# A change to a kernel

A Trainium2 kernel in raw Bass. Each change is traced through the code before it is run; then its result is given, and at the end why.

## The inputs

From the reference program:

~~~python
D_MODEL = 1024
BATCH = 1
SEQ = 1024
DEPTH = 1
RWKV_HEADS = 8
RWKV_HEAD_DIM = 64
RWKV_WIDTH = RWKV_HEADS * RWKV_HEAD_DIM
DECAY_LORA = 64
AAA_LORA = 64
GATE_LORA = 128
RWKV_COLS = 3 * RWKV_WIDTH + DECAY_LORA + AAA_LORA + GATE_LORA
GN_EPS = 64e-5
CONV_WIDTH = 512
CONV_GROUPS = 8
CONV_K = 31
CONV_COLS = 2 * CONV_WIDTH
GATE_COLS = 2 * D_MODEL
IN_COLS = RWKV_COLS + CONV_COLS + GATE_COLS
LN_EPS = 1e-5
RMS_EPS = 1e-6
PEER_HEADS = 8
N_KEYS = 128
N_EXPERTS = N_KEYS * N_KEYS
PEER_QDIM = 128
PEER_HALF = PEER_QDIM // 2
PEER_TOPK = 16
PEER_CHUNK = 128
PLE_DIM = 256
kernel_name = 'hybrid_rwkv7_conformer_peer'
_drawn_inputs = setup_inputs
def setup_inputs(seed: int = 0) -> dict:
    key = jax.random.key(seed)
    ks = jax.random.split(key, 32)
    L, D = DEPTH, D_MODEL
    n = lambda k, shape, scale: jax.random.normal(k, shape, jnp.float32) * scale
    gain = lambda k, shape: 1.0 + 0.05 * jax.random.normal(k, shape, jnp.float32)
    return {
        'x': n(ks[0], (BATCH, SEQ, D), 1.0),
        'p': n(ks[1], (DEPTH, BATCH, SEQ, PLE_DIM), 1.0),
        'norm_mix_g': gain(ks[2], (L, D)),
        'w_in': n(ks[3], (L, D, IN_COLS), D ** -0.5),
        'rwkv_mu': jax.random.uniform(ks[4], (L, RWKV_COLS), jnp.float32),
        'rwkv_w0': jax.random.uniform(ks[5], (L, RWKV_WIDTH), jnp.float32, -6.0, 0.0),
        'rwkv_w_up': n(ks[6], (L, DECAY_LORA, RWKV_WIDTH), 0.1),
        'rwkv_a0': n(ks[7], (L, RWKV_WIDTH), 0.5),
        'rwkv_a_up': n(ks[8], (L, AAA_LORA, RWKV_WIDTH), 0.5 * AAA_LORA ** -0.5),
        'rwkv_g_up': n(ks[9], (L, GATE_LORA, RWKV_WIDTH), GATE_LORA ** -0.5),
        'rwkv_k_k': 0.85 + n(ks[10], (L, RWKV_WIDTH), 0.05),
        'rwkv_k_a': gain(ks[11], (L, RWKV_WIDTH)),
        'rwkv_r_k': n(ks[12], (L, RWKV_HEADS, RWKV_HEAD_DIM), 0.1),
        'rwkv_lnx_g': gain(ks[13], (L, RWKV_WIDTH)),
        'rwkv_lnx_b': n(ks[14], (L, RWKV_WIDTH), 0.01),
        'rwkv_w_o': n(ks[15], (L, RWKV_WIDTH, D), RWKV_WIDTH ** -0.5),
        'conv_dw_w': n(ks[16], (L, CONV_K, CONV_WIDTH), CONV_K ** -0.5),
        'conv_dw_b': n(ks[17], (L, CONV_WIDTH), 0.01),
        'conv_ln_g': gain(ks[18], (L, CONV_WIDTH)),
        'conv_ln_b': n(ks[19], (L, CONV_WIDTH), 0.01),
        'conv_w_o': n(ks[20], (L, CONV_WIDTH, D), CONV_WIDTH ** -0.5),
        'w_out': n(ks[21], (L, D, D), D ** -0.5),
        'norm_ffn_g': gain(ks[22], (L, D)),
        'peer_w_q': n(ks[23], (L, D, PEER_HEADS * PEER_QDIM), D ** -0.5),
        'peer_sub_keys': n(ks[24], (L, PEER_HEADS, 2, N_KEYS, PEER_HALF), PEER_HALF ** -0.5),
        'peer_u': n(ks[25], (L, N_EXPERTS, D), D ** -0.5),
        'peer_v': n(ks[26], (L, N_EXPERTS, D), 0.5),
        'ple_w_proj': n(ks[27], (L, PLE_DIM, D), PLE_DIM ** -0.5),
        'ple_norm_g': gain(ks[28], (L, D)),
        'ple_w_gate': n(ks[29], (L, D, D), D ** -0.5),
        'final_norm_g': gain(ks[30], (D,)),
    }
def setup_inputs(seed=0):
    import zlib
    import numpy as np
    out = dict(_drawn_inputs(seed))
    spreads = {}
    factors = {'rwkv_lnx_b': 4.638, 'conv_dw_b': 3.223, 'conv_ln_b': 4.412, 'ple_norm_g': 6.457}
    for name, (base, spread) in spreads.items():
        noise = np.random.default_rng([zlib.crc32(name.encode()), seed]).standard_normal(out[name].shape)
        drawn = base * np.exp(spread * noise) if base else spread * noise
        out[name] = __import__('jax').numpy.asarray(drawn.astype(out[name].dtype))
    for name, factor in factors.items():
        out[name] = (out[name] * factor).astype(out[name].dtype)
    return out
~~~

## The kernel

This version passes the check below. Parts that the changes do not touch are left out, as marked.

~~~python
from contextlib import ExitStack, contextmanager
import numpy as np
import concourse.bass as bass
from concourse import mybir
F32 = mybir.dt.float32
U32 = mybir.dt.uint32
ALU = mybir.AluOpType
ACT = mybir.ActivationFunctionType
AX = mybir.AxisListType
P = 128
D = 1024
T = 1024
KT = D // P
NT = T // P
HALF = 512
# ... lines 16 to 18 left out
PAIRS = RW // P
# ... lines 20 to 25 left out
GATE_TILES = 2 * D // P
# ... lines 27 to 38 left out
COL, _n = {}, 0
for _name, _rows in VECS:
    COL[_name] = _n
# ... lines 42 to 52 left out
def col(tile, i):
    return tile[:, ds(i, 1)]
# ... lines 55 to 57 left out
    def sem(name):
        taken.append(nc.alloc_semaphore(name))
        return taken[-1]
# ... lines 61 to 64 left out
    def __init__(self, eng, sem, turn=0, each=0, start=0):
        self.eng, self.sem, self.turn, self.each, self.start, self.k = eng, sem, turn, each, start, 0
# ... lines 67 to 72 left out
    def wait(self, k=None):
# ... lines 74 to 79 left out
UW, VW, LW, RINGS = 4, 5, 4, 12
TOGETHER, LAST_TOGETHER = 1, 4
KS = TOPK // 2
SLOTS = NSEL
# ... lines 84 to 91 left out
MIX_AT = 66
# ... lines 93 to 97 left out
AHEAD_T, BEHIND_T, LATE_T = 2 * P, 2 * P, 4 * P
BLOCKS = ((AHEAD_T, BEHIND_T), (AHEAD_T + BEHIND_T, LATE_T))
BLOCK_COLS = [slice(first - AHEAD_T, first - AHEAD_T + size) for first, size in BLOCKS]
W_Q_PARTS = (slice(5, KT), slice(0, 2), slice(2, 5))
COL_TILES = RWKV_TILES + 2 * CONV_TILES + GATE_TILES
# ... lines 103 to 108 left out
AHEAD_COLS = sum(IN_GAPS.values()) // GATE_STEPS
GATE_T = P + BEHIND_T
# ... lines 111 to 114 left out
CHUNKS = 2
LOW, HIGH = slice(0, P // 2), slice(P // 2, P)
SUM_ROWS = [((slice(0, P), slice(0, P)),), ((LOW, HIGH), (HIGH, LOW))]
SUMS = [sum(len(r) for r in SUM_ROWS[:h]) for h in range(NH + 1)]
TAIL_AT, TAIL_SPAN, EARLY_TAILS = 4, 20, NT - 1 - LAG
def token_at(k):
# ... lines 121 to 146 stand in the diff
def head_slot(h):
# ... lines 148 to 171 left out
def column(m):
    if m < 2:
        return 3 * PAIRS + m
    if m < RWKV_TILES:
        return m - 2
    if m < RWKV_TILES + 2 * CONV_TILES:
        i, is_input = divmod(m - RWKV_TILES, 2)
        return RWKV_TILES + i + (0 if is_input else CONV_TILES)
    first = RWKV_TILES + 2 * CONV_TILES
    return first + (m - first + KT) % GATE_TILES
def kind(m):
    if m < RWKV_TILES:
        return "z"
    if m < RWKV_TILES + 2 * CONV_TILES:
        return "conv" if (m - RWKV_TILES) % 2 else "conv gate"
    return "gate"
def outputs_until(m):
    return sum(kind(i) in ("z", "conv") for i in range(m))
# ... lines 190 to 196 left out
def stores_until(m):
    return m - sum(kind(i) == "conv gate" for i in range(m))
def behind_tile(i):
# ... lines 200 to 205 stand in the diff
        return 0
# ... lines 207 to 210 left out
def behind_products(s):
    done, total = (sum(behind_weight(i) for i in range(n)) for n in (s, SLOTS))
    first = AHEAD_COLS * GATE_STEPS
    n = len(BEHIND_STEPS) - first
    return range(first + n * done // total, first + n * (done + behind_weight(s)) // total)
def late_room(s):
    if HEAVY[0] <= s < FILLED[0] or FILLED[1] <= s < MIX_AT + 32 or MIX_AT + 38 <= s < MIX_AT + 48:
# ... lines 218 to 224 stand in the diff
        n = min(room, KT - i % KT)
        at_[g] = range(i, i + n)
# ... lines 227 to 234 left out
def late_done(t, s, behind=0):
    return [i // KT for i in LATE.get(t * SLOTS + s - behind, range(0)) if i % KT == KT - 1]
def late_chunks_done(t, s):
    return [2 * i // KT for i in LATE.get(t * SLOTS + s, range(0)) if i % (KT // 2) == KT // 2 - 1]
def product_slot(k):
    return MIX_AT + 8 + k // 2 if k < KT else MIX_AT + 15 + (k - KT) // 2
# ... lines 241 to 249 stand in the diff
        return [s]
    steps = [BEHIND_STEPS[a] for a in behind_products(s)]
    return [i for i, j in steps if j == (GATE_STEPS if kind(behind_tile(i)) == "gate" else KT) - 1]
# ... lines 253 to 261 left out
def trunk(nc, io, dram):
    with ExitStack() as ctx:
        def buf(name, shape, dt=F32):
            return ctx.enter_context(nc.sbuf_tensor(name, shape, dt))
        sem = ctx.enter_context(semaphores(nc))
# ... lines 267 to 269 left out
        vec, cw, pc = buf("e_vec", [P, NVEC]), buf("e_cw", [P, TAPS * CONV_TILES]), buf("e_pc", [P, PAIRS, NC])
        wa_up, g_up = buf("e_wa_up", [P, RW]), buf("e_g_up", [P, RW])
        w_out, w_q = buf("e_w_out", [P, KT, D]), buf("e_w_q", [P, KT, D])
        w_ple, w_proj = w_out, w_q[:, 0:PLE // P, :]
        keys = buf("e_keys", [P, PH, NKEY])
        g_fin = w_q[:, PLE // P, :]
# ... lines 276 to 279 left out
        def part(at_, n, pattern=None, **sizes):
# ... lines 281 to 288 left out
        ring = [flat_zb[:, i * PAIRS * P:(i + 1) * PAIRS * P].rearrange("p (i t) -> p i t", i=PAIRS) for i in range(6)]
# ... lines 290 to 298 left out
        actT, qT = buf("e_actT", [P, KT, P]), buf("e_qT", [P, PH, P])
# ... lines 300 to 313 stand in the diff
        ahead = flat_q[:, 0:KT * AHEAD_T].rearrange("p (k t) -> p k t", k=KT)
        behind = v[:, 1:3, :].rearrange("p a d -> p (a d)").rearrange("p (k t) -> p k t", k=KT)
        late = late_x[:, :, :].rearrange("p a d -> p (a d)").rearrange("p (k t) -> p k t", k=KT)
# ... lines 317 to 323 left out
            return flat_q[:, taken - n:taken]
# ... lines 325 to 335 stand in the diff
        b_sum = a_rstd[:, AHEAD_T:]
        first_gates = [gt, a_rstd]
# ... lines 338 to 341 left out
        st = buf("e_stats", [P, 8])
# ... lines 343 to 358 left out
        pd = psum("e_pd", [P, D])
        acc = psum("e_acc", [P, D])
        ps, pl = psum("e_ps", [P, HALF]), psum("e_pl", [P, LATE_T])
        c = psum("e_c", [P, D])
# ... lines 363 to 384 stand in the diff
        s_rp, s_ra, s_rv = sem("e_rec_step_in_psum"), sem("e_rec_copied"), sem("e_rec_combined")
        s_gin, s_ring = sem("e_mixer_gate_in"), [sem(f"e_mixer_weights_in{i}") for i in range(RINGS)]
        s_wu, s_cg = sem("e_mixer_weights_used"), sem("e_conv_gated")
        s_mean, s_cen, s_ysq = sem("e_y_mean"), sem("e_y_centred"), sem("e_y_squared")
        s_yvar, s_yvinv, s_yrstd = sem("e_y_variance"), sem("e_y_variance_inverted"), sem("e_y_rstd")
        s_ys, s_y = sem("e_y_step"), sem("e_y_ready")
# ... lines 391 to 397 stand in the diff
        s_qps, s_qT, s_sc = sem("e_q_in_psum"), sem("e_qT_ready"), sem("e_scores_in_psum")
        s_head, s_topk = sem("e_head_copied"), sem("e_head_used")
        s_k, s_idx = sem("e_topk_step"), sem("e_indices_ready")
# ... lines 401 to 407 stand in the diff
        s_hhin, s_hh, s_h2 = sem("e_tile_h_in"), sem("e_tile_summed"), sem("e_tile_sum_out")
# ... lines 409 to 413 left out
# ... lines 414 to 438 stand in the diff
                stored(n, RWKV_TILES)
                sp.dma_start(zin, dram["z"][n]).then_inc(s_zin, 16)
            def conv_load(n):
# ... lines 442 to 458 stand in the diff
                if k == RINGS - 1:
# ... lines 460 to 465 stand in the diff
                    sp.wait_ge(s_ctr, n)
# ... lines 467 to 478 stand in the diff
                sp.wait_ge(s_ctr, after)
# ... lines 480 to 493 stand in the diff
                    sp.dma_start(xt, dram["h2"][m]).then_inc(s_tin, 16)
                if m < NT - 1:
                    p_load(m)
            def p_load(m):
# ... lines 498 to 501 left out
                sp.dma_start(pt, io["pT"][m]).then_inc(s_ptin, 16)
            def out_store(m):
# ... lines 504 to 513 stand in the diff
# ... lines 514 to 547 left out
            def block_store(b, m, src, s_stored):
                first, size = BLOCKS[b]
                n = slice(first // P, (first + size) // P)
                if kind(m) == "z":
                    sp.dma_start(dram["z"][n, :, column(m), :].rearrange("n p t -> p n t"), src.rearrange("p (n t) -> p n t", t=P))\
                        .then_inc(s_stored, 16)
                elif kind(m) == "conv":
                    sp.dma_start(dram["hconv"][column(m) - RWKV_TILES, :, PADT + first:PADT + first + size], src).then_inc(s_stored, 16)
                else:
                    if b == 0:
                        n = slice(first // P - 1, (first + size) // P)
                    sp.dma_start(dram["gates"][n, :, column(m) - RWKV_TILES - 2 * CONV_TILES, :].rearrange("n p t -> p n t"),
                                 src.rearrange("p (n t) -> p n t", t=P)).then_inc(s_stored, 16)
            def behind_store(i):
                m, o = behind_tile(i), behind_stores_until(i)
                if kind(m) == "z":
# ... lines 564 to 576 stand in the diff
            for m in range(UW):
                ahead_w(m)
            for x, (first, size) in zip((behind, late), BLOCKS):
# ... lines 580 to 613 left out
            for t in range(NT + LAG + 1):
                for s in range(SLOTS):
                    if t == 0:
# ... lines 617 to 621 left out
                        if s == SLOTS - 1:
# ... lines 623 to 628 stand in the diff
                    for m in late_done(t, s, 2):
                        if kind(m) != "conv gate":
# ... lines 631 to 635 left out
                    if t + 1 < NT:
# ... lines 637 to 646 stand in the diff
# ... lines 647 to 654 left out
        def _(pool):
# ... lines 656 to 695 left out
# ... lines 696 to 707 stand in the diff
                    pool.wait_ge(s_bm, COL_TILES)
            def gather_u(n, j):
# ... lines 710 to 723 stand in the diff
                for s in range(SLOTS):
                    if v_at(t, s):
# ... lines 726 to 732 stand in the diff
        def _(pe):
# ... lines 734 to 834 left out
            def product(lhs, w, kt, h, out):
                for k in range(kt):
                    last = pe.matmul(out[:, h * HALF:(h + 1) * HALF], lhs[:, k, :], w[:, k, h * HALF:(h + 1) * HALF],
# ... lines 838 to 847 stand in the diff
# ... lines 848 to 963 left out
            def tail_turned(m):
# ... lines 965 to 968 left out
                if m:
# ... lines 970 to 976 stand in the diff
# ... lines 977 to 1066 left out
            def behind_product(a):
# ... lines 1068 to 1075 stand in the diff
                        pe.wait_ge(s_bf[i % 2], i // 2)
                    else:
                        pe.wait_ge(s_af[i % 2], COL_TILES // 2)
# ... lines 1079 to 1086 left out
                if j == (GATE_STEPS if gate else KT) - 1:
                    last.then_inc(s_bm, 1)
            def late_product(i):
                m, k = divmod(i, KT)
# ... lines 1091 to 1096 stand in the diff
                if in_half == KT // 2 - 1:
                    last.then_inc(s_lu, 1)
# ... lines 1099 to 1151 left out
        def _(act):
# ... lines 1153 to 1245 left out
            def ahead_out(m):
# ... lines 1247 to 1253 left out
                if kind(m) == "conv gate":
                    if m > RWKV_TILES:
                        act.wait_ge(s_af[1], m // 2)
                    act.activation(a_cg, src, ACT.Sigmoid).then_inc(s_af[m % 2], 1)
                if kind(m) == "gate":
                    g = m - RWKV_TILES - 2 * CONV_TILES
# ... lines 1260 to 1273 stand in the diff
                    act.wait_ge(s_asum, KT)
                if k >= 3:
                    act.wait_ge(s_bsum, k - 2)
                into = a_sq[k % 2] if k else b_sum
# ... lines 1278 to 1321 stand in the diff
            def y_root(n):
                act.wait_ge(s_yvinv, n + 1)
                act.activation(yrstd, yrstd, ACT.Sqrt).then_inc(s_yrstd, 1)
# ... lines 1325 to 1448 left out
                            if kind(behind_tile(i)) != "conv":
# ... lines 1450 to 1474 left out
        def _(dve):
# ... lines 1476 to 1633 left out
            def block_variance():
                dve.wait_ge(s_bsum, KT)
                view = b_sum
                for b, cols in enumerate(BLOCK_COLS):
# ... lines 1638 to 1667 stand in the diff
# ... lines 1668 to 1720 left out
            def front_rstd(n):
                at_ = rstd_at(n)
                if n >= 2:
# ... lines 1724 to 1730 stand in the diff
# ... lines 1731 to 1903 left out
                dve.scalar_tensor_tensor(out=ahead[:, k, :], in0=ahead[:, k, :], scalar=col(vec, COL["mix_g"] + k),
                                         in1=a_rstd[:, 0:AHEAD_T], op0=ALU.mult, op1=ALU.mult).then_inc(s_aT, 1)
            dve.tensor_scalar(omm[:, :], vec[:, COL["mu"]:COL["mu"] + RWKV_TILES], -1.0, 1.0, ALU.mult, ALU.add).then_inc(s_aT, 1)
# ... lines 1907 to 1922 left out
            for t in range(NT + LAG + 1):
                if t < NT:
                    dve.wait_ge(s_c, t + 1)
                for s in range(SLOTS):
# ... lines 1927 to 1948 left out
                    if t == 0 and s:
# ... lines 1950 to 1955 stand in the diff
# ... lines 1956 to 1959 left out
def program(nc, io, out):
    dram = {"z": nc.dram_tensor("shifted_projection", (NT, P, RWKV_TILES, P), F32).ap(),
            "hconv": nc.dram_tensor("conv_input", (CONV_TILES, P, PADT + T), F32).ap(),
            "gates": nc.dram_tensor("mixer_gates", (NT, P, GATE_TILES, P), F32).ap(),
            "h": nc.dram_tensor("h_after_mixer", (NT, P, D), F32).ap(),
            "h2": nc.dram_tensor("h_after_experts", (NT, P, D), F32).ap(),
            "out": out}
    trunk(nc, io, dram)
VEC_INPUTS = dict(mu="rwkv_mu", w0="rwkv_w0", a0="rwkv_a0", k_k="rwkv_k_k", k_a="rwkv_k_a", r_k="rwkv_r_k",
# ... lines 1969 to 1977 left out
    vec = np.concatenate([a[VEC_INPUTS[name]][0].reshape(-1, P) for name, _ in VECS]).T
# ... lines 1979 to 1987 left out
        "w_c": column_tiles(a["conv_w_o"][0]),
        "w_out": row_tiles(a["w_out"][0]),
        "w_q": row_tiles(a["peer_w_q"][0]),
        "w_ple": row_tiles(a["ple_w_gate"][0]),
        "w_proj": row_tiles(a["ple_w_proj"][0]),
# ... lines 1993 to 2003 left out
    arrays, io = {}, {}
# ... lines 2005 to 2007 left out
        io[name] = nc.dram_tensor(f"in_{name}", a.shape, mybir.dt.from_np(a.dtype), kind="ExternalInput").ap()
# ... lines 2009 to 2012 left out
~~~

## The check

Each version is built for the chip and then run in the instruction-level simulator with its race detector on. The run must end, and the outputs must be finite and agree with the reference within bounds. A version can fail by a data race, a semaphore race, a deadlock, NaN or inf, wrong values, a read of memory that it has not written, or a refusal by the build. The simulator fills memory that was never written with NaN and refuses most reads of bytes that still belong to an earlier tile. The race detector takes semaphore waits and drains, with what follows from them, as order. Queue order serves between TensorE's matmuls and transposes, except in the row-tile case below; on another engine it does not order a compute instruction's write after an earlier compute instruction's read, whatever the distance. It also counts as data races, when nothing orders them, two engines on one PSUM bank and 32-partition quadrant, reads included; two matmuls from different row tiles of one tiling mode into one bank and quadrant; and two Pool instructions in which different Q7 cores both read or both write the same 16 partitions, the cores being counted from each operand's start partition. A wait on an engine's compute instruction covers its earlier compute instructions. Most reads of SBUF or PSUM bytes last written under another tensor's name are refused, padding included.

## Change 1, to the kernel above

~~~diff
--- before.py
+++ after.py
@@ -121,26 +121,54 @@
     return (P // LANES) * (k % LANES) + k // LANES
 def strip_of(lane, h):
     return lane ^ (2 * h)
-MORE_AT = 3 * SLOTS + 64
+ROWS = UW + VW + LW + 2
+KEPT_FROM, LAST_AT = 4, 6 * SLOTS + MIX_AT + 30
+KEPT_RING = (0, 1, 2, 3, 4, 5, 9, 10)
+MORE_AT, PARK_AT = 3 * SLOTS + 64, SLOTS - 12
 U_FIRST, V_FIRST = list(range(UW)), list(range(UW, UW + VW - 1))
+V_MORE = V_FIRST + [UW + VW - 1]
 U_LATER = U_FIRST + [UW + VW, UW + VW + 1]
-V_LATER = V_FIRST + [UW + VW - 1, UW + VW + 2, UW + VW + 3]
+V_LATER = V_MORE + [UW + VW + 2, UW + VW + 3]
+LATE_ROWS = list(range(UW + VW, UW + VW + LW))
+GATE_ROW, X_ROW = ROWS - 2, ROWS - 1
+GATES_AT, X_AT = MIX_AT, MIX_AT + 18
+LENT = {GATE_ROW: [(1, SLOTS, SLOTS + GATES_AT - 12), (2, SLOTS + MIX_AT + 40, 2 * SLOTS + GATES_AT - 12),
+                   *((t, (t - 1) * SLOTS + MIX_AT + 40, t * SLOTS + GATES_AT - 12) for t in range(3, NT - 1))],
+        X_ROW: [(1, SLOTS, SLOTS + X_AT - 12), *((t, t * SLOTS + 26, t * SLOTS + X_AT - 12) for t in range(2, NT - 1))]}
+LENT_TO = {GATE_ROW: "v", X_ROW: "v"}
+def lent_now(g, kind):
+    return [i for i in LENT if LENT_TO[i] == kind and any(first <= g < end for _, first, end in LENT[i])]
 def gather_rows():
-    free_from, turns, held = [-1] * (UW + VW + LW), [0] * (UW + VW + LW), [None] * (UW + VW + LW)
-    u_rows, v_rows = [], []
+    free_from, turns, held = [-1] * ROWS, [0] * ROWS, [None] * ROWS
+    u_rows, v_rows, last_use = [], [], {}
     def take(g, among, kind, m, rows):
         i = min(among, key=lambda b: free_from[b])
         turns[i] += 1
         rows.append((i, turns[i], held[i]))
         free_from[i], held[i] = g, (kind, m)
+        for period, first, end in LENT.get(i, ()):
+            if first <= g < end:
+                last_use[i, period] = (kind, m)
     for g in range(NT * SLOTS + V_LAG):
+        if g == LAST_AT:
+            for i in LATE_ROWS:
+                held[i] = ("mixed", NT - 1)
+        for i in LENT:
+            for period, first, _ in LENT[i]:
+                if g == first:
+                    held[i] = ("lent", period)
         if g >= V_LAG:
-            among = V_FIRST if g < MORE_AT else V_LATER if g < NT * SLOTS else V_LATER + U_LATER
+            more = V_FIRST if g < MORE_AT else V_MORE
+            among = more + lent_now(g, "v") if g < LAST_AT else V_LATER if g < NT * SLOTS else V_LATER + U_LATER
             take(g, among, "v", g - V_LAG, v_rows)
+        if g == PARK_AT:
+            parked_after = max(held[i][1] for i in LATE_ROWS) + 1
+            for i in LATE_ROWS:
+                held[i] = None
         if g < NT * SLOTS:
-            take(g, U_FIRST if g < MORE_AT else U_LATER, "u", g, u_rows)
-    return u_rows, v_rows
-U_ROWS, V_ROWS = gather_rows()
+            take(g, U_FIRST + LATE_ROWS if g < PARK_AT else U_FIRST + lent_now(g, "u") if g < LAST_AT else U_LATER, "u", g, u_rows)
+    return u_rows, v_rows, parked_after, last_use
+U_ROWS, V_ROWS, PARKED_AFTER, LAST_USE = gather_rows()
 def v_at(t, s):
     q = t * SLOTS + s - V_LAG
     return divmod(q, NSEL) if 0 <= q < NT * NSEL else None
@@ -200,6 +228,9 @@
     return (i + FIRST_GATE) % COL_TILES
 def behind_stores_until(i):
     return i - sum(kind(behind_tile(j)) == "conv gate" for j in range(i))
+OUTS = 4
+def stored_of(outs, r):
+    return (outs - r + OUTS - 1) // OUTS
 BEHIND_STEPS = [(i, j) for i in range(COL_TILES) for j in range(GATE_STEPS if kind(behind_tile(i)) == "gate" else KT)]
 def behind_weight(s):
     if not BEHIND_AT <= s < BEHIND_END:
@@ -218,7 +249,7 @@
         return 0
     return 2 if 10 <= s < REC_AT or s >= MIX_AT + 48 else 1
 def late_slots():
-    at_, g, i = {}, SLOTS + 2, 0
+    at_, g, i = {}, SLOTS + KT + 3, 0
     first = g
     while i < COL_TILES * KT:
         room = late_room(g % SLOTS) if g >= first else 0
@@ -241,9 +272,14 @@
 def ring_slot(n, k):
     return MIX_AT if k < RINGS else product_slot(k - RINGS)
 def ring_turn(n, k):
-    i = k % RINGS
-    return i, n * (2 if i < 2 * KT - RINGS else 1) + k // RINGS + 1
+    def uses(n):
+        return [j % RINGS for j in range(2 * KT)] if n < KEPT_FROM else list(KEPT_RING)
+    j = k if n < KEPT_FROM else k - KT
+    i = uses(n)[j]
+    return i, sum(uses(m).count(i) for m in range(n)) + uses(n)[:j + 1].count(i)
 def ring_loads_at(n, s):
+    if n >= KEPT_FROM:
+        return list(range(KT, 2 * KT)) if s == MIX_AT else []
     return [k for k in range(2 * KT) if s == ring_slot(n, k)]
 def behind_done(s):
     if s < AHEAD_COLS:
@@ -300,14 +336,16 @@
         mixt = actT
         p_kk, p_nrm = actT[:, 0:PAIRS, :], actT[:, PAIRS:, :]
         csq, cmean, crstd = actT[:, 0:CONV_TILES, :], actT[:, CONV_TILES, :], actT[:, CONV_TILES + 1, :]
-        xin, gt = buf("e_x", [P, D]), buf("e_gt", [P, D])
-        hh = xin
+        x_room, gt = buf("e_x", [P, D + 2]), buf("e_gt", [P, D])
+        xin = x_room[:, 0:D]
+        hh = x_room
         side = buf("e_side", [P, D + 2])
         xt = side[:, 0:D]
         pt = gbc[:, 0, 0:PLE // P, :]
         u = [buf(f"e_u{i}", [P, D]) for i in range(UW)]
         v, late_x = buf("e_v", [P, VW, D]), buf("e_late", [P, LW, D])
-        rows_in = [u[i][:, :] for i in range(UW)] + [v[:, i, :] for i in range(VW)] + [late_x[:, i, :] for i in range(LW)]
+        rows_in = [u[i][:, :] for i in range(UW)] + [v[:, i, :] for i in range(VW)] + [late_x[:, i, :] for i in range(LW)] + [gt[:, :], xin]
+        kept = [late_x[:, m // 2, m % 2 * HALF:(m % 2 + 1) * HALF].rearrange("p (i t) -> p i t", i=PAIRS) for m in range(KT)]
         a_rstd = v[:, 0, :]
         wd = [buf(f"e_wd{i}", [P, QUARTER * WROW]) for i in range(2)]
         flat_q = w_q[:, :, :].rearrange("p k d -> p (k d)")
@@ -325,11 +363,9 @@
         a_zp = [scratch(AHEAD_T + 8)[:, 0:AHEAD_T + 1] for i in range(2)]
         a_dz, a_cg = scratch(AHEAD_T), scratch(AHEAD_T)
         a_zo = [scratch(AHEAD_T) for i in range(2)]
-        b_zs = [side[:, i * 513:i * 513 + BEHIND_T + 1] for i in range(2)]
-        b_zo = [side[:, i * 513 + BEHIND_T + 1:i * 513 + 2 * BEHIND_T + 1] for i in range(2)]
-        b_gate = [side[:, i * 513:i * 513 + GATE_T] for i in range(2)]
+        b_rooms = [side[:, 0:513], side[:, 513:], x_room[:, 0:513], x_room[:, 513:], wd[0][:, 0:513], wd[1][:, 0:513]]
         x_second = [wd[k // (KT // 2)][:, k % (KT // 2) * P:(k % (KT // 2) + 1) * P] for k in range(KT)]
-        l_zs, l_zo = side[:, 0:LATE_T + 1], side[:, LATE_T + 1:2 * LATE_T + 1]
+        l_out = [side[:, i * 513:i * 513 + LATE_T] for i in range(2)]
         omm = buf("e_omm", [P, RWKV_TILES])
         z_last, z_last_b = buf("e_z_last", [P, RWKV_TILES]), buf("e_z_last_b", [P, RWKV_TILES])
         a_sq = [xin, gt]
@@ -363,22 +399,21 @@
         pi = pd[:, :].rearrange("p (b t) -> p b t", b=2)
         score_px, idx_px, coef_px = ps[:, 0:2 * NKEY].rearrange("p (e k) -> p e k", e=2), ps[:, 2 * NKEY:2 * NKEY + P], ps[:, 3 * NKEY:3 * NKEY + P]
         s_const, s_iota = sem("e_constants"), sem("e_iota_then_spread_buffers_made")
-        s_w_q, s_w_tail = [sem(f"e_query_weights_in{i}") for i in range(len(W_Q_PARTS))], sem("e_tail_weights_in")
+        s_w_q = [sem(f"e_query_weights_in{i}") for i in range(len(W_Q_PARTS))]
         s_ident, s_vec, s_up, s_x = sem("e_identity_made"), sem("e_vectors_in"), sem("e_up_weights_in"), [sem(f"e_xT_pair_in{i}") for i in range(KT // 2)]
-        s_asq, s_asum, s_avar, s_arstd = sem("a_x_squared"), sem("a_squares_summed"), sem("a_variance_inverted"), sem("a_rstd_ready")
+        s_asq, s_asum, s_avar, s_arstd = sem("a_x_squared"), sem("a_squares_summed"), sem("a_then_b_variance_inverted"), sem("a_rstd_then_b_rstd_ready_then_second_tile_kept")
         s_adve, s_aT, s_bT = sem("a_vector_step"), sem("a_first_tokens_normed"), sem("b_tokens_normed")
         s_bx, s_bsq, s_bsum = sem("b_xT_in"), sem("b_x_squared"), sem("b_squares_summed")
-        s_bdve, s_bvar, s_brstd = sem("b_vector_step"), sem("b_variance_inverted"), sem("b_rstd_ready")
+        s_bdve = sem("b_vector_step")
         s_lw, s_lu = [sem(f"l_w_in{i}") for i in range(CHUNKS)], sem("l_w_chunk_used")
-        s_lf, s_lo, s_lst = sem("l_psum_free"), sem("l_z_ready"), sem("l_output_stored")
+        s_lf, s_lo, s_lst = sem("l_output_ready"), sem("l_z_scaled"), [sem(f"l_output_stored{i}") for i in range(2)]
         s_aw, s_am = [sem(f"a_w_in{i}") for i in range(UW)], sem("a_column_tile_in_psum")
         s_af, s_adz = [sem(f"a_psum_pair_free{i}") for i in range(2)], sem("a_z_difference")
         s_ao, s_ast = sem("a_output_ready"), [sem(f"a_output_stored{i}") for i in range(2)]
-        s_second = sem("a_second_tile_kept")
         s_zlast = sem("a_last_column_kept")
         s_bw, s_bm = [sem(f"b_w_in{i}") for i in range(BW)], sem("b_column_tile_in_psum")
         s_bf = [sem(f"b_psum_free{i}") for i in range(2)]
-        s_bo, s_bst = sem("b_output_ready"), [sem(f"b_output_stored{i}") for i in range(2)]
+        s_bo, s_bst = sem("b_output_ready"), [sem(f"b_output_stored{i}") for i in range(OUTS)]
         s_zin, s_hc = sem("e_rec_inputs_in"), sem("e_conv_inputs_in")
         s_pp, s_pa, s_pv = sem("e_prep_in_psum"), sem("e_prep_scalar_step"), sem("e_prep_vector_step")
         s_tap, s_cs, s_cv, s_ca = sem("e_conv_tap"), sem("e_conv_sum"), sem("e_conv_normed"), sem("e_conv_scalar_step")
@@ -391,7 +426,7 @@
         s_yg, s_mix = sem("e_y_gated"), sem("e_mixed")
         s_xin = sem("e_x_in")
         s_hps, s_h, s_hout = sem("e_h_in_psum"), sem("e_h_ready"), sem("e_h_out")
-        s_w_out, s_keys = sem("e_out_weights_in"), sem("e_keys_in")
+        s_w_out, s_keys = sem("e_out_weights_then_kept_conv_weights_then_tail_weights_in"), sem("e_keys_in")
         s_fv, s_var, s_rstd = sem("e_h_mean_square"), sem("e_h_variance"), sem("e_h_rstd")
         s_sq = sem("e_h_squared")
         s_ctr, s_cT = sem("e_c_turned"), sem("e_cT_ready")
@@ -401,7 +436,7 @@
         s_sub, s_exp, s_gates = sem("e_score_less_max"), sem("e_exp"), sem("e_gates_step")
         s_fidx, s_itr, s_idxT = sem("e_indices_as_floats"), sem("e_indices_turned"), sem("e_token_indices_ready")
         s_c = sem("e_tile_switched")
-        s_row = [sem(f"e_rows_in{i}") for i in range(UW + VW + LW)]
+        s_row = [sem(f"e_rows_in{i}") for i in range(ROWS)]
         s_dot, s_gelu, s_coef = sem("e_dot"), sem("e_gelu"), sem("e_coef")
         s_cotr, s_coT, s_wd = sem("e_coef_turned"), sem("e_coefT_ready"), sem("e_weights_spread")
         s_vmm = sem("e_v_added")
@@ -414,25 +449,32 @@
         s_out, s_outd = sem("e_out_ready"), sem("e_out_stored")
         block = ctx.enter_context(nc.Block())
         rows2 = (slice(0, HD), slice(HD, P))
+        def b_room(o):
+            return b_rooms[o % OUTS + (2 if o >= GATE_TILES and o % OUTS >= 2 else 0)]
+        def b_zs(o):
+            return b_room(o)[:, 0:BEHIND_T + 1]
+        def b_zo(o):
+            return b_room(o)[:, BEHIND_T + 1:2 * BEHIND_T + 1]
         def rstd_at(n):
             return 7 if n % 2 else 1
         def tail_parts(m):
             return [slice(0, HALF), slice(HALF, D)] if m == NT - 1 else [slice(0, D)]
         def tail_h(m):
-            return hh[:, :] if m == NT - 1 else xt
+            return xin if m == NT - 1 else xt
         @block.sync
         def _(sp):
             def stored(n, m):
                 b = block_of(n)
                 if b == 1:
-                    sp.wait_ge(s_lst, 16 * stores_until(m))
+                    for i in range(2):
+                        sp.wait_ge(s_lst[i], 16 * stores_until(m) // 2)
                 elif b is None and m <= FIRST_GATE:
                     for i in range(2):
                         sp.wait_ge(s_ast[i], 16 * outputs_until(m) // 2)
                 else:
                     outs = m - FIRST_GATE if m > FIRST_GATE else behind_stores_until(m + GATE_TILES)
-                    for i in range(2):
-                        sp.wait_ge(s_bst[i], 16 * outs // 2)
+                    for r in range(OUTS):
+                        sp.wait_ge(s_bst[r], 16 * stored_of(outs, r))
             def rec_load(n):
                 sp.wait_ge(s_y, n)
                 sp.wait_ge(s_wu, 2 * KT * (n - 1) + 9)
@@ -442,17 +484,22 @@
                 sp.wait_ge(s_tap, n * TAPS * CONV_TILES)
                 stored(n, RWKV_TILES + 2 * CONV_TILES)
                 sp.dma_start(hc[:, :, :], dram["hconv"][:, :, n * P:n * P + PADT + P].rearrange("i p t -> p i t")).then_inc(s_hc, 16)
+            def given_back(i, period):
+                if (i, period) in LAST_USE:
+                    kind_, m = LAST_USE[i, period]
+                    sp.wait_ge({"u": s_dot, "v": s_vmm}[kind_], m + 1)
             def gate_load(n, which):
                 if which:
                     sp.wait_ge(s_cg, n + 1)
                 else:
                     sp.wait_ge(s_sq, n)
+                    given_back(GATE_ROW, n - 1)
                 stored(n, RWKV_TILES + 2 * CONV_TILES + (1 + which) * KT)
                 sp.dma_start(gt[:, :].rearrange("p (k t) -> p k t", t=P),
                              dram["gates"][n, :, (1 - which) * KT:(2 - which) * KT, :]).then_inc(s_gin, 16)
             def ring_load(n, which, m):
                 k = which * KT + m
-                if k >= RINGS:
+                if k >= RINGS and n < KEPT_FROM:
                     sp.wait_ge(s_wu, 2 * KT * n + k - RINGS + 1)
                 else:
                     sp.wait_ge(s_rp, REC_PE * 2 * (n + 1))
@@ -460,6 +507,10 @@
                     sp.wait_ge(s_rv, REC_DVE * 2 * (n + 1))
                 i = ring_turn(n, k)[0]
                 sp.dma_start(ring[i][:, :, :], io[("w_c", "w_r")[which]][m]).then_inc(s_ring[i], 16)
+            def kept_load():
+                sp.wait_ge(s_lu, CHUNKS * COL_TILES)
+                for m in range(KT):
+                    sp.dma_start(kept[m][:, :, :], io["w_c"][m]).then_inc(s_w_out, 16)
             def x_load(n):
                 if n:
                     sp.wait_ge(s_sq, n)
@@ -467,12 +518,16 @@
                     sp.wait_ge(s_hout, 16 * n)
                 else:
                     sp.wait_ge(s_bsum, KT - 1)
+                if n == 1:
+                    stored(0 + 1, COL_TILES)
                 if n >= 3:
                     sp.wait_ge(s_h2, 16 * (n - 2))
-                sp.dma_start(xin[:, :], io["x"][n]).then_inc(s_xin, 16)
+                if n:
+                    given_back(X_ROW, n - 1)
+                sp.dma_start(xin, io["x"][n]).then_inc(s_xin, 16)
             def h_store(n):
                 sp.wait_ge(s_h, 2 * (n + 1))
-                sp.dma_start(dram["h"][n], xin[:, :]).then_inc(s_hout, 16)
+                sp.dma_start(dram["h"][n], xin).then_inc(s_hout, 16)
             def sum_load(n):
                 after = min(n + 3, NT)
                 sp.wait_ge(s_hout, 16 * after)
@@ -480,14 +535,15 @@
                 sp.wait_ge(s_sq, after)
                 if n:
                     sp.wait_ge(s_h2, 16 * n)
-                sp.dma_start(hh[:, :], dram["h"][n]).then_inc(s_hhin, 16)
+                sp.dma_start(xin, dram["h"][n]).then_inc(s_hhin, 16)
             def sum_store(n):
                 sp.wait_ge(s_hh, SUMS[NH] * (n + 1))
-                sp.dma_start(dram["h2"][n], hh[:, :]).then_inc(s_h2, 16)
+                sp.dma_start(dram["h2"][n], xin).then_inc(s_h2, 16)
             def tail_loads(m):
                 if m < NT - 1:
                     if m == 0:
-                        sp.wait_ge(s_lst, 16 * stores_until(COL_TILES))
+                        for i in range(2):
+                            sp.wait_ge(s_lst[i], 16 * stores_until(COL_TILES) // 2)
                     else:
                         sp.wait_ge(s_out, m)
                     sp.wait_ge(s_h2, 16 * (m + 1))
@@ -504,10 +560,13 @@
                 sp.wait_ge(s_out, m + 1)
                 sp.dma_start(dram["out"][m], gt[:, :]).then_inc(s_outd, 16)
             def front(n, s):
-                if s == (30 if n else 2):
+                lent = n >= 2
+                if s == (X_AT if lent else MIX_AT if n == 1 else 30 if n else 2):
                     x_load(n)
-                if n and s == 30:
+                if n and s == (GATES_AT if lent else 30):
                     gate_load(n, 0)
+                if n == KEPT_FROM and s == MIX_AT:
+                    kept_load()
                 for k in ring_loads_at(n, s):
                     ring_load(n, k // KT, k % KT)
                 if n and s == MIX_AT + 13:
@@ -564,13 +623,15 @@
                     sp.wait_ge(s_bo, m + 1)
                 else:
                     sp.wait_ge(s_bf[i % 2], i // 2 + 1)
-                block_store(0, m, b_gate[o % 2] if kind(m) == "gate" else b_zo[o % 2], s_bst[o % 2])
+                block_store(0, m, b_room(o)[:, 0:GATE_T] if kind(m) == "gate" else b_zo(o), s_bst[o % OUTS])
             def late_store(m):
-                if kind(m) == "z":
-                    sp.wait_ge(s_lo, m + 1)
-                else:
-                    sp.wait_ge(s_lf, m + 1)
-                block_store(1, m, l_zo, s_lst)
+                sp.wait_ge(s_lf, m + 1)
+                o = stores_until(m)
+                block_store(1, m, l_out[o % 2], s_lst[o % 2])
+            def late_load():
+                sp.wait_ge(s_dot, PARKED_AFTER)
+                first, size = BLOCKS[1]
+                sp.dma_start(late, io["xT"][:, :, first:first + size].rearrange("k p t -> p k t")).then_inc(s_bx, 16)
             for k in range(KT):
                 sp.dma_start(ahead[:, k, :], io["xT"][k][:, 0:AHEAD_T]).then_inc(s_x[k // 2], 16)
             sp.dma_start(vec[:, :], io["vec"]).then_inc(s_vec, 16)
@@ -623,6 +684,8 @@
                             behind_store(COL_TILES - 1)
                             for q in range(CHUNKS):
                                 late_w(q)
+                        if s == SLOTS - 2:
+                            late_load()
                     for q in late_chunks_done(t, s):
                         if q + CHUNKS < CHUNKS * COL_TILES:
                             late_w(q + CHUNKS)
@@ -637,10 +700,10 @@
                         front(t + 1, s)
                     if t == NT - 2 and s == SLOTS - 1:
                         sp.wait_ge(s_hps, 2 * NT)
-                        sp.dma_start(w_ple[:, :, :], io["w_ple"]).then_inc(s_w_tail, 16)
+                        sp.dma_start(w_ple[:, :, :], io["w_ple"]).then_inc(s_w_out, 16)
                         sp.wait_ge(s_qps, 2 * NT)
-                        sp.dma_start(w_proj, io["w_proj"]).then_inc(s_w_tail, 16)
-                        sp.dma_start(g_fin, io["g_fin"].to_broadcast([P, D])).then_inc(s_w_tail, 16)
+                        sp.dma_start(w_proj, io["w_proj"]).then_inc(s_w_out, 16)
+                        sp.dma_start(g_fin, io["g_fin"].to_broadcast([P, D])).then_inc(s_w_out, 16)
                     if tail_step(t, s):
                         m, k = tail_step(t, s)
                         if k == 0:
@@ -696,12 +759,26 @@
             step(pool.iota(ioti[:, :], [[1, TOPK]], base=0, channel_multiplier=0))
             pool.tensor_copy(iot[:, :], ioti[:, :]).then_inc(s_iota, 1)
             def spread_buffers_made():
-                pool.wait_ge(s_bm, GATE_TILES)
+                for r in range(OUTS):
+                    pool.wait_ge(s_bst[r], 16 * stored_of(stores_until(COL_TILES), r))
                 for i in range(2):
                     pool.memset(wd[i][:, :], 0.0).then_inc(s_iota, 1)
-            def row_free(i, held):
-                if held:
+            def row_free(i, held, first):
+                if held and held[0] == "mixed":
+                    pool.wait_ge(s_wu, (2 * held[1] + 1) * KT)
+                elif held and held[0] == "lent" and i == GATE_ROW:
+                    pool.wait_ge(s_sq, held[1] + 1)
+                elif held and held[0] == "lent":
+                    if held[1] == 1:
+                        pool.wait_ge(s_hout, 16 * 2)
+                        pool.wait_ge(s_ctr, 2)
+                        pool.wait_ge(s_sq, 2)
+                    else:
+                        pool.wait_ge(s_h2, 16 * (held[1] - 1))
+                elif held:
                     pool.wait_ge({"u": s_dot, "v": s_vmm}[held[0]], held[1] + 1)
+                elif first and i in LATE_ROWS:
+                    pool.wait_ge(s_bsq, len(BLOCKS) * KT)
                 elif i >= UW + VW - 1:
                     pool.wait_ge(s_lu, CHUNKS * COL_TILES)
                 elif i >= UW:
@@ -710,14 +787,14 @@
                 i, turn, held = U_ROWS[n * NSEL + j]
                 if j % TOPK == 0:
                     pool.wait_ge(s_idx, n * PH + j // TOPK + 1)
-                row_free(i, held)
+                row_free(i, held, turn == 1)
                 pool.indirect_dma_start(out=rows_in[i], out_offset=None, in_=io["u_tab"],
                                         in_offset=bass.IndirectOffsetOnAxis(ap=idx[n % 2][:, j:j + 1], axis=0)).then_inc(s_row[i], 16)
             def gather_v(n, j):
                 (i, turn, held), k = V_ROWS[n * NSEL + j], token_at(j)
                 if j == 0:
                     pool.wait_ge(s_idxT, n + 1)
-                row_free(i, held)
+                row_free(i, held, turn == 1)
                 pool.indirect_dma_start(out=rows_in[i], out_offset=None, in_=io["v_tab"],
                                         in_offset=bass.IndirectOffsetOnAxis(ap=idxT[n % (LAG + 1)][:, k:k + 1], axis=0)).then_inc(s_row[i], 16)
             for t in range(NT + LAG + 1):
@@ -726,7 +803,7 @@
                         gather_v(*v_at(t, s))
                     if t < NT:
                         gather_u(t, s)
-                    if t == 0 and s == SLOTS - 8:
+                    if t == 1 and s == 4:
                         spread_buffers_made()
         CONSTANTS = 1 + 2 + 1 + 3 + 2 + 1 + 5 + 2 * 10 + 1
         @block.tensor
@@ -838,10 +915,15 @@
                                      start=(k == 0), stop=(k == kt - 1))
                 return last
             def mixer_product(n, which, m, x):
-                at_, turn = ring_turn(n, which * KT + m)
-                pe.wait_ge(s_ring[at_], 16 * turn)
+                if which == 0 and n >= KEPT_FROM:
+                    pe.wait_ge(s_w_out, 16 * (1 + KT))
+                    w = kept[m]
+                else:
+                    at_, turn = ring_turn(n, which * KT + m)
+                    pe.wait_ge(s_ring[at_], 16 * turn)
+                    w = ring[at_]
                 for i in range(PAIRS):
-                    last = pe.matmul(pd[:, m * P:(m + 1) * P], ring[at_][:, i, :], x[:, i, :],
+                    last = pe.matmul(pd[:, m * P:(m + 1) * P], w[:, i, :], x[:, i, :],
                                      start=(i == 0), stop=(i == PAIRS - 1))
                 last.then_inc(s_wu, 1)
             def prep(n, k):
@@ -970,7 +1052,7 @@
                     pe.wait_ge(s_gp, m)
                 else:
                     pe.wait_ge(s_qT, 2 * NT)
-                    pe.wait_ge(s_w_tail, 16 * 3)
+                    pe.wait_ge(s_w_out, 16 * (1 + KT + 3))
                 turned(tail_h(m), s_ttr)
             def ple_gate(m, part):
                 if part == 0:
@@ -1068,8 +1150,8 @@
                 i, j = BEHIND_STEPS[a]
                 gate = kind(behind_tile(i)) == "gate"
                 if a == 0:
-                    pe.wait_ge(s_bT, len(BLOCKS) * KT)
-                    pe.wait_ge(s_second, 2)
+                    pe.wait_ge(s_bT, KT)
+                    pe.wait_ge(s_arstd, 5)
                 if j == 0:
                     pe.wait_ge(s_bw[i % BW], 16 * (i // BW + 1))
                     if i >= 2:
@@ -1091,6 +1173,8 @@
                 half, in_half = divmod(k, KT // 2)
                 if k == 0 and m:
                     pe.wait_ge(s_lf, m)
+                if i == 0:
+                    pe.wait_ge(s_bT, 2 * KT)
                 if in_half == 0:
                     pe.wait_ge(s_lw[half], 16 * (m + 1))
                 last = pe.matmul(pl[:, :], w_late[:, half, in_half, :], late[:, k, :], start=(k == 0), stop=(k == KT - 1))
@@ -1260,14 +1344,15 @@
                     if g == 0:
                         act.wait_ge(s_bsum, KT)
                     if g == KT:
-                        act.wait_ge(s_bT, len(BLOCKS) * KT)
+                        act.wait_ge(s_bT, KT)
+                        act.wait_ge(s_arstd, 3)
                     act.activation(first_gates[g // KT][:, g % KT * P:(g % KT + 1) * P], src[:, 0:P], ACT.Sigmoid)\
                         .then_inc(s_af[m % 2], 1)
             def second_kept(i):
                 act.wait_ge(s_aT, KT)
                 first = i * KT // 2
                 act.activation(wd[i][:, 0:KT // 2 * P].rearrange("p (k t) -> p k t", t=P), ahead[:, first:first + KT // 2, P:],
-                               ACT.Copy).then_inc(s_second, 1)
+                               ACT.Copy).then_inc(s_arstd, 1)
             def block_square(k):
                 if k == 0:
                     act.wait_ge(s_bx, 16 * len(BLOCKS))
@@ -1278,44 +1363,51 @@
                 for x, cols in zip((behind, late), BLOCK_COLS):
                     act.activation(into[:, cols], x[:, k, :], ACT.Square).then_inc(s_bsq, 1)
             def block_root():
-                act.wait_ge(s_bvar, 1)
-                act.activation(a_rstd[:, AHEAD_T:], a_rstd[:, AHEAD_T:], ACT.Sqrt).then_inc(s_brstd, 1)
+                act.wait_ge(s_avar, 2)
+                act.activation(b_sum[:, BLOCK_COLS[0]], b_sum[:, BLOCK_COLS[0]], ACT.Sqrt).then_inc(s_arstd, 1)
+                act.activation(pl[:, :], b_sum[:, BLOCK_COLS[1]], ACT.Sqrt).then_inc(s_arstd, 1)
             def behind_out(i):
                 act.wait_ge(s_bm, i + 1)
                 m, o, first = behind_tile(i), behind_stores_until(i), i % 2 * HALF
                 src = acc[:, first:first + BEHIND_T]
-                if o >= 2:
-                    act.wait_ge(s_bst[o % 2], 16 * (o // 2))
+                if o >= OUTS:
+                    act.wait_ge(s_bst[o % OUTS], 16 * (o // OUTS))
+                if o == 2:
+                    act.wait_ge(s_hout, 16)
+                    act.wait_ge(s_ctr, 1)
+                    act.wait_ge(s_sq, 1)
                 if kind(m) == "z":
                     if m == 0:
                         act.wait_ge(s_aT, KT + 1)
                         act.wait_ge(s_zlast, RWKV_TILES)
                     mu = col(vec, COL["mu"] + column(m))
-                    act.activation(b_zs[o % 2][:, 0:1], col(z_last, column(m)), ACT.Copy)
-                    act.activation(b_zs[o % 2][:, 1:], src, ACT.Copy, scale=mu)
+                    act.activation(b_zs(o)[:, 0:1], col(z_last, column(m)), ACT.Copy)
+                    act.activation(b_zs(o)[:, 1:], src, ACT.Copy, scale=mu)
                     act.activation(col(z_last_b, column(m)), src[:, BEHIND_T - 1:], ACT.Copy, scale=mu)
-                    act.activation(b_zo[o % 2], src, ACT.Copy, scale=col(omm, column(m))).then_inc(s_bf[i % 2], 1)
+                    act.activation(b_zo(o), src, ACT.Copy, scale=col(omm, column(m))).then_inc(s_bf[i % 2], 1)
                 if kind(m) == "conv gate":
-                    act.activation(b_zs[o % 2][:, 0:BEHIND_T], src, ACT.Sigmoid).then_inc(s_bf[i % 2], 1)
+                    act.activation(b_zs(o)[:, 0:BEHIND_T], src, ACT.Sigmoid).then_inc(s_bf[i % 2], 1)
                 if kind(m) == "gate":
-                    act.activation(b_gate[o % 2], acc[:, first:first + GATE_T], ACT.Sigmoid).then_inc(s_bf[i % 2], 1)
+                    act.activation(b_room(o)[:, 0:GATE_T], acc[:, first:first + GATE_T], ACT.Sigmoid).then_inc(s_bf[i % 2], 1)
             def late_out(m):
                 act.wait_ge(s_lu, CHUNKS * (m + 1))
-                i = stores_until(m)
+                o = stores_until(m)
+                out = l_out[o % 2]
                 if m == 0:
+                    for r in range(OUTS):
+                        act.wait_ge(s_bst[r], 16 * stored_of(stores_until(COL_TILES), r))
                     for e in range(2):
-                        act.wait_ge(s_bst[e], 16 * stores_until(COL_TILES) // 2)
                         act.wait_ge(s_bf[e], COL_TILES // 2)
-                else:
-                    act.wait_ge(s_lst, 16 * i)
+                if kind(m) == "conv gate":
+                    act.wait_ge(s_lst[(o + 1) % 2], 16 * ((o + 1) // 2))
+                    act.activation(l_out[(o + 1) % 2], pl[:, :], ACT.Sigmoid).then_inc(s_lf, 1)
+                elif o >= 2:
+                    act.wait_ge(s_lst[o % 2], 16 * (o // 2))
                 if kind(m) == "z":
-                    act.activation(l_zs[:, 0:1], col(z_last_b, column(m)), ACT.Copy)
-                    act.activation(l_zs[:, 1:], pl[:, :], ACT.Copy, scale=col(vec, COL["mu"] + column(m)))
-                    act.activation(l_zo, pl[:, :], ACT.Copy, scale=col(omm, column(m))).then_inc(s_lf, 1)
-                if kind(m) == "conv gate":
-                    act.activation(l_zs[:, 0:LATE_T], pl[:, :], ACT.Sigmoid).then_inc(s_lf, 1)
+                    act.activation(out[:, 0:1], pl[:, 0:1], ACT.Identity, scale=col(omm, column(m)), bias=col(z_last_b, column(m)))
+                    act.activation(out[:, 1:], pl[:, 1:], ACT.Copy, scale=col(omm, column(m))).then_inc(s_lo, 1)
                 if kind(m) == "gate":
-                    act.activation(l_zo, pl[:, :], ACT.Sigmoid).then_inc(s_lf, 1)
+                    act.activation(out, pl[:, :], ACT.Sigmoid).then_inc(s_lf, 1)
             def y_square(n):
                 act.wait_ge(s_cen, n + 1)
                 act.activation(sq, y[:, :, :].rearrange("p i t -> p (i t)"), ACT.Square).then_inc(s_ysq, 1)
@@ -1638,30 +1730,39 @@
                     dve.tensor_scalar(b_sum[:, cols], pd[:, b * HALF:b * HALF + BLOCKS[b][1]], 1.0 / D, RMS_EPS,
                                       ALU.mult, ALU.add).then_inc(s_bdve, 1)
                 dve.wait_ge(s_bdve, 2)
-                dve.reciprocal(view, view).then_inc(s_bvar, 1)
+                dve.reciprocal(view, view).then_inc(s_avar, 1)
             def block_normed(k):
-                dve.wait_ge(s_brstd, 1)
-                for x, cols in zip((behind, late), BLOCK_COLS):
-                    dve.scalar_tensor_tensor(out=x[:, k, :], in0=x[:, k, :], scalar=col(vec, COL["mix_g"] + k),
-                                             in1=b_sum[:, cols], op0=ALU.mult, op1=ALU.mult).then_inc(s_bT, 1)
+                dve.wait_ge(s_arstd, 2)
+                dve.scalar_tensor_tensor(out=behind[:, k, :], in0=behind[:, k, :], scalar=col(vec, COL["mix_g"] + k),
+                                         in1=b_sum[:, BLOCK_COLS[0]], op0=ALU.mult, op1=ALU.mult).then_inc(s_bT, 1)
+            def late_normed(k):
+                dve.wait_ge(s_arstd, 3)
+                dve.wait_ge(s_bx, 16 * (len(BLOCKS) + 1))
+                dve.scalar_tensor_tensor(out=late[:, k, :], in0=late[:, k, :], scalar=col(vec, COL["mix_g"] + k),
+                                         in1=pl[:, :], op0=ALU.mult, op1=ALU.mult).then_inc(s_bT, 1)
             def behind_out(i):
                 m, o = behind_tile(i), behind_stores_until(i)
                 if kind(m) == "z":
                     dve.wait_ge(s_bf[i % 2], i // 2 + 1)
-                    dve.tensor_tensor(b_zo[o % 2], b_zs[o % 2][:, 0:BEHIND_T], b_zo[o % 2], ALU.add).then_inc(s_bo, 1)
+                    dve.tensor_tensor(b_zo(o), b_zs(o)[:, 0:BEHIND_T], b_zo(o), ALU.add).then_inc(s_bo, 1)
                 else:
                     dve.wait_ge(s_bm, i + 1)
                     dve.wait_ge(s_bf[0], i // 2 + 1)
-                    dve.tensor_tensor(b_zo[o % 2], acc[:, i % 2 * HALF:i % 2 * HALF + BEHIND_T], b_zs[o % 2][:, 0:BEHIND_T], ALU.mult)\
+                    dve.tensor_tensor(b_zo(o), acc[:, i % 2 * HALF:i % 2 * HALF + BEHIND_T], b_zs(o)[:, 0:BEHIND_T], ALU.mult)\
                         .then_inc(s_bf[i % 2], 1)
             def late_out(m):
+                o = stores_until(m)
+                out = l_out[o % 2]
                 if kind(m) == "z":
-                    dve.wait_ge(s_lf, m + 1)
-                    dve.tensor_tensor(l_zo, l_zs[:, 0:LATE_T], l_zo, ALU.add).then_inc(s_lo, 1)
+                    dve.wait_ge(s_lo, m + 1)
+                    dve.scalar_tensor_tensor(out=out[:, 1:], in0=pl[:, 0:LATE_T - 1], scalar=col(vec, COL["mu"] + column(m)),
+                                             in1=out[:, 1:], op0=ALU.mult, op1=ALU.add).then_inc(s_lf, 1)
                 else:
                     dve.wait_ge(s_lu, CHUNKS * (m + 1))
                     dve.wait_ge(s_lf, m)
-                    dve.tensor_tensor(l_zo, pl[:, :], l_zs[:, 0:LATE_T], ALU.mult).then_inc(s_lf, 1)
+                    if o >= 2:
+                        dve.wait_ge(s_lst[o % 2], 16 * (o // 2))
+                    dve.tensor_tensor(out, pl[:, :], l_out[(o + 1) % 2], ALU.mult).then_inc(s_lf, 1)
             def conv_gated(n):
                 dve.wait_ge(s_wu, (2 * n + 1) * KT)
                 if n:
@@ -1724,7 +1825,7 @@
                     dve.wait_ge(s_gelu, n - 1)
                 dve.wait_ge(s_h, 2 * (n + 1))
                 dve.wait_ge(s_mix, n + 1)
-                dve.tensor_tensor_reduce(gt[:, :], xin[:, :], xin[:, :], 1.0, 0.0, ALU.mult, ALU.add, st[:, at_ - 1:at_]).then_inc(s_sq, 1)
+                dve.tensor_tensor_reduce(gt[:, :], xin, xin, 1.0, 0.0, ALU.mult, ALU.add, st[:, at_ - 1:at_]).then_inc(s_sq, 1)
                 variance(at_ - 1, n + 1, s_sq, s_fv, s_var)
             def head(n, h, stage):
                 s = sc
@@ -1950,6 +2051,8 @@
                         for i in behind_done(s - 1):
                             if kind(behind_tile(i)) in ("z", "conv"):
                                 behind_out(i)
+                    if t == 1 and 3 <= s < 3 + KT:
+                        late_normed(s - 3)
                     for m in late_done(t, s, 1):
                         if kind(m) in ("z", "conv"):
                             late_out(m)
~~~

### Trace

**Step 1, hunks in order.**
- Slot tables: `ROWS`=15, with rows 13 (`gt`) and 14 (`xin`) lent to v gathers, late rows 9..12 lent to u before `PARK_AT`, and `held` gains "lent" and "mixed".
- `OUTS`=4 with `stored_of`. `late_slots` starts at SLOTS+11 instead of SLOTS+2.
- `ring_turn` and `ring_loads_at`: from tile 4 only w_r goes through the ring, in slots 0-5, 9, 10.
- Buffers: `e_x` grows by 2 columns; `kept` views `late_x`; `b_rooms` spans `side`, `x_room`, `wd`; `l_out` has two halves of `side`.
- Semaphores: `s_w_tail`, `s_second`, `s_bvar`, `s_brstd` fold into others; `s_bst` 2→4, `s_lst` 1→2, `s_row` 13→15.
- SP: `given_back`, `kept_load`, `late_load`, moved x and gate loads.
- Pool: `row_free` cases; wd memset moved to t=1, s=4.
- PE: `mixer_product` reads `kept`; changed first waits.
- ACT/DVE: late rstd goes into `pl`; `late_normed`; new late z formula; four behind rooms.

**Step 2, behind outputs.** RWKV_TILES is 14, conv columns 8, gates 16, so COL_TILES=38 and 34 outputs are stored. `stored_of(34, r)` gives 9, 9, 8, 8, which sum to 34. The wait for o=4 is `16 * (o // OUTS)`=16, the store of o=0; for o=33, slot 1, it is 8 stores, namely 1, 5, ..., 29. Both are right.

Rooms: o=2 and 3 land in `x_room`. Is tile 0's h still there? ACT waits `s_hout` 16, `s_ctr` 1, `s_sq` 1, which cover the store, the PE turn and the DVE square. For o≥16, slots 2 and 3 move to `wd`, where `x_second` lay. The first such write is o=18 and waits `s_bm` 19; the sixteen gate columns are then finished on PE. The Pool memset waits for every behind store, so `wd` is quiet then.

**Step 3, x_load(1).** It moved to t=0, s=66 and adds `stored(0 + 1, COL_TILES)`. If FIRST_GATE is 22, outs=16, four stores per slot, covering each `x_room` gate. Could SP block on a store that it issues later? `gate_load(1, 0)` at slot 30 already needs 8 gate stores, and the sixteenth must precede slot 66. The behind weights and the store lag are left out, so the exact slot cannot be formed. Eight gates by slot 30 is a pace that puts sixteen near slot 60 if it holds. This remains a risk, not a shown fault.

**Step 4, late rows lent to u.** A first take has `turn == 1` and `held` None, so Pool waits `s_bsq` 16. ACT increments once per k and block, so all reads of raw `late` are over. At g=116 `held` is cleared. `late_load` at slot 126 waits `s_dot` at `PARKED_AFTER`, the greatest u index held plus one; DVE's dots cover the earlier ones. It brings `s_bx` to 48, and `late_normed` waits for 48. ACT's wait for 32 cannot be met by the third load, since that load follows dots far downstream.

**Step 5, late rstd in PSUM.** `block_root` writes `pl` after `s_avar` 2; DVE's `late_normed` reads it as its only PSUM input, legal in fp32. PE's first late product waits `s_bT` 16, i.e. all eight reads. `a_rstd` is overwritten by first gates only after `s_bT` 8 and `s_arstd` 3, so `b_sum` has been consumed. `s_arstd` counts 1 (ahead), 2 and 3 (roots), 5 (second kept). Values 2 and 3 mean the roots only if `second_kept` is called after `block_root`; those calls are left out. The semaphore name states that order, and nothing printed contradicts it.

**Step 6, late outputs.** For z, column 0 is pl0·omm + z_last_b, and `z_last_b` already carries mu. Columns 1.. get ACT's omm product, then DVE adds pl shifted by one times mu. That equals the old sum. `s_lo` counts z tiles 0..13, so m+1 fits. ACT and DVE reads of the bank are ordered by `s_lo`; PE returns on `s_lf`.

Conv gate m=14, o=14: it writes slot 1 and waits `s_lst[1]` 7·16, outputs 1..13. The conv, also o=14, writes slot 0 after 7·16. At o=15 the gate takes slot 0 after 8 stores, and DVE's write to slot 1 follows its own earlier read through `wait_ge(s_lf, m)`. The first gate, m=22, o=18, rewrites slot 0, read by DVE at m=21; PE's wait on `s_lf` 22 and ACT's on `s_lu` chain it. The end gives 17 stores per slot, and 16·34//2 agrees.

**Step 7, kept weights and ring.** Eight [4,128] blocks fit four rows of 1024. `kept_load` waits `s_lu` 76. `s_w_out` runs 1, 9, 12 loads; tail loads wait `s_hps` 2·NT, after every mixer wait for 9, so no wait is met by foreign increments. "mixed" waits `s_wu` 120, tile 7's conv products. Ring turn for slot 9 at tile 4 is 5, after four earlier uses. Its reload waits on tile 4's recurrence, behind tile 3's products on PE. `rec_load` waits for nine products of the previous tile; the ring choice skips 6, 7, 8, but the aliases of 6..11 are left out. The late start loses about nine slots; its end against t=3, s=66 cannot be formed.

**Step 8, lent gt and xin.** `gt` period p waits `s_sq` p+1, the last DVE write of tile p; `gate_load(p+1, 0)` waits `given_back(GATE_ROW, p)`. Could `out_store` from `gt` collide? Tails need `w_ple`, loaded at the end of t=6, whereas lending ends at t=6, s=54. That suspicion falls away.

`xin` period 1 waits `s_hout` 32, `s_ctr` 2, `s_sq` 2. Period t≥2 waits `s_h2` 16(t-1), the store of sum t-2, and `sum_load(t-2)` itself needs h up to tile t. `x_load` then waits the last v use, gathered at least twelve slots earlier. These agree at t=2 and t=6.

**Step 9, wider names.** `hh` is now 1026 columns; the printed full-width uses became `xin`. Semaphores net +1, SBUF +8 bytes before padding; neither total can be formed.

**Step 10, weighing.** No printed line shows a fault. The open places are SP's wait in `x_load(1)`, the `kept_load` timing and the `s_arstd` order; a failure in the first two would most likely be a hang. The riskiest new access is the u gather over raw `late`, closed by `wait_ge(s_bsq, len(BLOCKS) * KT)` and, on return, `wait_ge(s_dot, PARKED_AFTER)`. The forecast is a pass.

Verdict before the run: it passes the check (chance of passing: 70 in 100).

### Result

The version passed the check. It also gave the right result on a Trainium2 chip.

## Why change 1 passed

A near version failed with a data race:

~~~text
RaceCondition: Single-core race (core 0)
WRITE(e_late) without proper synchronization with prior op READ(e_late) which is PE instruction #7020, but this WRITE is only synchronized with PE instructions through #7016. The current op is SDMA packets on SWDGE queue 0 (qPoolDynamic) engines 0,1,2,3,4,5,6,7,8,9,10,11,12,13,14,15 (#1602 on engine 0).
Prior Instruction I-18334 :  PE Matmult wait:S[e_rows_in11]>=240 out=[dt.float32@e_acc_set:[[1024, 32], [1, 512]]] in=[dt.float32@e_late_set+2048:[[4096, 128], [1, 512]], dt.float32@e_wd1_set+128:[[516, 128], [1, 32]]] start_tensor_calc=False stop_tensor_calc=True tile_size=(128, 32) tile_position=(0, 0) 
[cut]
~~~

From that version to this one:

~~~diff
--- before.py
+++ after.py
@@ -151,4 +151,7 @@
                 last_use[i, period] = (kind, m)
     for g in range(NT * SLOTS + V_LAG):
+        if g == LAST_AT:
+            for i in LATE_ROWS:
+                held[i] = ("mixed", NT - 1)
         for i in LENT:
             for period, first, _ in LENT[i]:
@@ -159,7 +162,4 @@
             among = more + lent_now(g, "v") if g < LAST_AT else V_LATER if g < NT * SLOTS else V_LATER + U_LATER
             take(g, among, "v", g - V_LAG, v_rows)
-        if g == LAST_AT:
-            for i in LATE_ROWS:
-                held[i] = ("mixed", NT - 1)
         if g == PARK_AT:
             parked_after = max(held[i][1] for i in LATE_ROWS) + 1
~~~

From `LAST_AT` on, v gathers may use rows 11 and 12, which lie in `late_x` and hold kept conv weights. The danger is the row's recorded previous use. `take` stores `held[i]` in the row list and then replaces it; `row_free` makes Pool wait on that value. Here `held[i] = ("mixed", NT - 1)` is set before the v take, so the first gather waits `s_wu` 120 and the next waits `s_vmm` of that v use.

The near version set it after the take. Rows 9 to 12 each had 14 u turns by `PARK_AT` = 116, row 11 last at g=110. It is therefore the oldest of `V_LATER` at `LAST_AT` = 864 and takes turn 15. The late assignment erased that ("v", m), so the following gather waited only on `s_wu`.

The message fits: the prior PE read waits `e_rows_in11` >= 240, which is 16·15, and reads `e_late_set+2048`, row 11; an SWDGE write is ordered only through #7016, not #7020.

The near version's turn-15 gather itself recorded None, so its own `row_free` wait was only `s_lu`, not the last conv products; the message reports the following gather, not this one.

The rule is in the check: order comes from semaphore waits and drains and what follows from them, and here the gather's write needs such a wait that follows PE's earlier read. The wait sequence comes from the code.

The trace in hindsight. The forecast was right. Step 7 came nearest, with "mixed" waiting `s_wu` 120, (2·7+1)·8. It did not ask whether the marker is set before or after the take, so the deciding order went unchecked, and step 10 picked the raw-late access instead. Step 3's pace "near slot 60" and step 5's call order of `second_kept` rested on left-out lines or a guess. The pass settles the hang doubts about `x_load(1)` and `kept_load`, and shows no failure from step 5's call order.

To carry over. When a build-time table of buffer owners gains a one-time ownership change, check whether it is recorded before or after that step's own take, and follow the wait of both that take and the next.
